# A change to a kernel

A Trainium2 kernel in Tile for eight cores. Each change is traced through the code before it is run; then its result is given, and at the end why.

## The inputs

From the reference program:

~~~python
D_MODEL = 1024
BATCH = 1
SEQ = 256
DEPTH = 2
HEAD_DIM = 64
ATTN_Q_HEADS = 8
ATTN_KV_HEADS = 2
ATTN_GROUP = ATTN_Q_HEADS // ATTN_KV_HEADS
ATTN_WIDTH = ATTN_Q_HEADS * HEAD_DIM
ATTN_KV_WIDTH = ATTN_KV_HEADS * HEAD_DIM
WINDOW = 128
ATTN_BLOCK = 128
RWKV_HEADS = 8
RWKV_WIDTH = RWKV_HEADS * HEAD_DIM
DECAY_LORA = 64
ICLR_LORA = 64
GATE_LORA = 128
RWKV_SIZES = (RWKV_WIDTH, RWKV_WIDTH, RWKV_WIDTH, DECAY_LORA, ICLR_LORA, GATE_LORA)
RWKV_COLS = sum(RWKV_SIZES)
RWKV_LN_EPS = 64e-5
RET_HEADS = 8
RET_WIDTH = RET_HEADS * HEAD_DIM
RET_CHUNK = 128
ROPE_BASE = 10000.0
N_BRANCH = 3
IN_SIZES = (ATTN_WIDTH, ATTN_KV_WIDTH, ATTN_KV_WIDTH, RWKV_COLS,
            RET_WIDTH, RET_WIDTH, RET_WIDTH, RET_WIDTH, N_BRANCH * D_MODEL)
IN_WIDTH = sum(IN_SIZES)
D_FF = -((-8 * D_MODEL) // (3 * 256)) * 256
NORM_EPS = 1e-6
kernel_name = 'hybrid_swa_rwkv7_retention_block'
~~~

The reference program's inputs, by name, type and shape, before any split over the cores:

~~~text
x: bfloat16 [1, 256, 1024]
norm1_g: bfloat16 [2, 1024]
w_in: bfloat16 [2, 1024, 7680]
attn_q_norm_g: bfloat16 [2, 64]
attn_k_norm_g: bfloat16 [2, 64]
attn_sinks: bfloat16 [2, 8]
w_attn_o: bfloat16 [2, 512, 1024]
rwkv_shift_mu: bfloat16 [2, 1792]
rwkv_w0: bfloat16 [2, 512]
rwkv_w2: bfloat16 [2, 64, 512]
rwkv_a0: bfloat16 [2, 512]
rwkv_a2: bfloat16 [2, 64, 512]
rwkv_g2: bfloat16 [2, 128, 512]
rwkv_k_k: bfloat16 [2, 512]
rwkv_k_a: bfloat16 [2, 512]
rwkv_r_k: bfloat16 [2, 8, 64]
rwkv_lnx_g: bfloat16 [2, 512]
rwkv_lnx_b: bfloat16 [2, 512]
w_rwkv_o: bfloat16 [2, 512, 1024]
w_ret_o: bfloat16 [2, 512, 1024]
w_out: bfloat16 [2, 1024, 1024]
norm2_g: bfloat16 [2, 1024]
w_ffn_gate: bfloat16 [2, 1024, 2816]
w_ffn_up: bfloat16 [2, 1024, 2816]
w_ffn_down: bfloat16 [2, 2816, 1024]
~~~

## The kernel

This version passes the check below. Parts that the changes do not touch are left out, as marked.

~~~python
import numpy as np
import ml_dtypes
import concourse.bass as bass
from concourse import mybir
A = mybir.ActivationFunctionType
OP = mybir.AluOpType
AX = mybir.AxisListType
BF = mybir.dt.bfloat16
F32 = mybir.dt.float32
ALL8 = ("core_a", "core_b", "hbm")
GROUPS = [list(range(8))]
L = 2
# ... lines 13 to 23 left out
def _consts():
    i = np.arange(128)
    c = {}
    c["ident"] = np.eye(128)
# ... lines 28 to 32 left out
    for b in (1, 4, 16):
        same = (j[:, None] // (4 * b)) == (j[None, :] // (4 * b))
        lev.append((same & (j[:, None] // b < j[None, :] // b)).astype(np.float64))
    c["lev"] = np.tile(np.concatenate(lev, 1), (2, 1))
    c["idc"] = np.tile(np.eye(64), (2, 2))
# ... lines 38 to 41 left out
    names = ["ident", "mar", "lev", "idc", "nid", "amask"]
# ... lines 43 to 59 left out
def kernel(tc, ins, outs):
    nc = tc.nc
    PE, V, S, G = nc.tensor, nc.vector, nc.scalar, nc.gpsimd
# ... lines 63 to 72 left out
    with es:
# ... lines 74 to 76 left out
        pools = {t: es.enter_context(tc.psum_pool(name=f"p{t}", bufs=b)) for t, b in (("R", 4), ("N", 2), ("B", 2))}
        cnt = [0]
        def sb(shape, dt=BF, tag=None, bufs=None):
            cnt[0] += 1
            kw = {}
            if tag is not None:
                kw["tag"] = tag
            if bufs is not None:
                kw["bufs"] = bufs
            return ap.tile(shape, dt, name=f"t{cnt[0]}", **kw)
        def ps(tag, shape, dt=F32):
            cnt[0] += 1
            return pools[tag].tile(list(shape), dt, name=f"p{tag}{cnt[0]}", tag=tag)
        def mm(o, l, r, start=True, stop=True):
            PE.matmul(o, l, r, start=start, stop=stop)
# ... lines 92 to 104 left out
        ident = idt[:]
        wrm = cp.tile([128, 1], F32, name="wrm")
        V.memset(wrm[:], 0.0)
        S.activation(wrm[:], wrm[:], A.Tanh)
# ... lines 109 to 117 left out
        for r, nme in ((10, "rwkv_w0"), (12, "rwkv_a0"), (14, "rwkv_k_k"), (16, "rwkv_k_a")):
            dmag(out=vrow[r:r + 2, 0:64], in_=ins[nme][:, :])
# ... lines 120 to 124 left out
        for r, nme in ((5, "attn_q_norm_g"), (7, "attn_k_norm_g")):
            dmag(out=vrow2[r:r + 2, 0:64], in_=ins[nme][:, :])
        dmag(out=vrow2[4:5, :], in_=ins["norm1_g"][1:2, bass.ds(pidg * 128, 128)])
        W = []
        def load_front(l, d):
# ... lines 130 to 138 left out
            for nme, k in (("w2", "rwkv_w2"), ("a2", "rwkv_a2")):
                t = d[nme] = wp.tile([128, 64], BF, name=f"{nme}{l}")
                q(out=t[0:64, :], in_=ins[k][l])
                q(out=t[64:128, :], in_=ins[k][l])
        def load_win(l, d):
# ... lines 144 to 150 left out
            d["g2"] = wp.tile([128, 64], BF, name=f"g2{l}")
            dma(out=d["g2"][:], in_=ins["rwkv_g2"][l])
# ... lines 153 to 155 left out
        def load_rest(l, d, after=None):
            def hold(t):
                if after is not None:
                    G.tensor_copy(t[0:1, 0, 0:1], after[0:1, 2:3])
            for b, n in (("wao", "w_attn_o"), ("wto", "w_ret_o"), ("wro", "w_rwkv_o")):
                t = d[b] = wp.tile([128, 8, 128], BF, name=f"{b}{l}")
                src = ins[n][l].rearrange("(h p) c -> p h c", p=64)
                hold(t)
                dma(out=t[0:64], in_=src)
                if n != "w_rwkv_o":
                    dma(out=t[64:128], in_=src)
# ... lines 167 to 182 left out
        for o, nme in ((0, "rwkv_lnx_g"), (64, "rwkv_lnx_b")):
            dma(out=brow[:, :, o:o + 64], in_=ins[nme][:, :].unsqueeze(0))
# ... lines 185 to 205 left out
        pt = ps("N", [128, 8], BF)
        PE.transpose(pt[:], grow[:], ident[0:8, 0:8])
# ... lines 208 to 216 left out
        for k in range(8):
            p = ps("RRRRNNBB"[k], (128, 256), BF)
            for n in range(2):
                PE.transpose(p[:, n * 128:(n + 1) * 128], xn[:, n, k * 128:(k + 1) * 128], ident)
            if k in (2, 4, 6):
                V.tensor_scalar_mul(xTp[0][:, k, 16:272], p[:], gcol[:, k:k + 1])
            else:
                S.activation(xTp[0][:, k, 16:272], p[:], A.Copy, scale=gcol[:, k:k + 1])
            xps.append(p)
        for k in range(8):
            V.scalar_tensor_tensor(xlo[:, k, :], xps[k][:], gcol[:, k:k + 1], xTp[0][:, k, 16:272], OP.mult, OP.subtract)
        for n in range(2):
            S.activation(junk[:], xn[:, n, :], A.Square, accum_out=ss0[:, n:n + 1], scale=1.0 / 32)
        vec = cp.tile([128, 24], F32, name="vec")
        vec2 = cp.tile([128, 9], F32, name="vec2")
# ... lines 232 to 240 left out
        def vec_consts():
            V.tensor_copy(vrow[0:20, 64:128], vrow[0:20, 0:64])
            pt = ps("N", [128, 20], BF)
            PE.transpose(pt[:], vrow[0:20, :], ident[0:20, 0:20])
# ... lines 245 to 247 left out
            V.tensor_scalar(oh[:], vec[:, 16:18], -0.5, 1.0, OP.mult, OP.add)
# ... lines 249 to 254 left out
        def late_consts():
            for l in range(L):
                V.tensor_scalar_mul(rkb[:, l, :], half2[:], vec[:, 18 + l:19 + l])
            pt = ps("N", [128, 9], BF)
            PE.transpose(pt[:], vrow2[:], ident[0:9, 0:9])
            S.copy(vec2[:], pt[:])
            G.tensor_tensor(ggc[:], vec2[:, 5:7], vec2[:, 7:9], OP.mult)
            G.tensor_scalar_mul(ggc[:], ggc[:], 0.125)
            for l in range(L):
                pb_ = ps("N", [128, 129])
                mm(pb_[:], onesb[0:1, :], brow[0:1, l, :])
                t = cp.tile([128, 129], F32, name=f"bb{l}")
                S.copy(t[:], pb_[:])
                bb.append(t)
        xres = cp.tile([128, 256], F32, name="xres0")
        def late_x():
            p = ps("B", (128, 256), BF)
            for n in range(2):
                PE.transpose(p[:, n * 128:(n + 1) * 128], xs_n[:, n, :], ident)
            S.copy(xres[:], p[:])
        def root(ss, eps, w):
            r = sb([128, w], F32, tag=f"rs{w}", bufs=4)
            root_to(r[:], ss, eps)
            return r
# ... lines 279 to 289 stand in the diff
            root_to(r3[:, 1:3], t, 1e-6)
            return r3
        def rows(tag, r3):
            p = ps(tag, [128, 129])
            for n in range(2):
                hn = slice(64 * n, 64 * n + 64)
                mm(p[hn, 1:129], r3[:, 1 + n:2 + n].to_broadcast([128, 64]), identf)
                mm(p[hn, 0:1], r3[:, n:n + 1].to_broadcast([128, 64]), identf[:, 127:128])
            return p
        def rows_all(tag, r3):
            p = ps(tag, [128, 257])
            mm(p[:, 0:1], r3[:, 0:1].to_broadcast([128, 128]), identf[:, 0:1])
            for n in range(2):
                mm(p[:, 1 + 128 * n:129 + 128 * n], r3[:, 1 + n:2 + n].to_broadcast([128, 128]), identf)
            rb = sb([128, 257], F32, tag="rb", bufs=2)
            S.copy(rb[:], p[:])
            return rb
        def rstd_parts(st, r):
            t = sb([128, 1], F32, tag="ssum", bufs=2)
            V.tensor_reduce(t[:], st.rearrange("p r n -> p n r"), axis=AX.X, op=OP.add)
            root_to(r, t[:], 1e-6)
        rstd = rstd_x(ss0[:])
        XO = 16
        PE_ONLY = {mybir.EngineType.PE}
        PE_DVE = {mybir.EngineType.PE, mybir.EngineType.DVE}
        for l in range(L):
            d = W[l]
            xp = xTp[l]
            last = l + 1 == L
            vN = sb([128, 2, 64], BF, tag="vN")
            yo = sb([128, 2, 64], BF, tag="yo")
# ... lines 321 to 327 stand in the diff
                load_rest(1, W[1], rstd)
            def proj_c(p, w, cols):
                for j, c0 in cols:
                    for k in range(8):
# ... lines 332 to 337 stand in the diff
                proj_c(pA, d["wl"], ((0, 0), (1, 64)))
                if l == 0:
                    proj_c(pB, d["wrkv"], ((0, 64),))
                    vec_consts()
                rb2 = rows("R", rstd)
                proj_c(pB, d["wrkv"], ((1, 0), (2, 128)) if l == 0 else ((0, 64), (1, 0), (2, 128)))
                rbs = sb([128, 129], F32, tag="rb2")
                S.copy(rbs[:], rb2[:])
                hs = []
                def mix(p, j, mrow, dt, nme):
                    h, dd = hs[p]
                    z = sb([128, 128], dt, tag=f"z{nme}")
                    V.scalar_tensor_tensor(z[:], dd[:, j, :], vc(mrow + l), h[:, j, 1:129], OP.mult, OP.add)
                    return z
                hA = sb([128, 2, 129], F32, tag="hA")
                dA = sb([128, 2, 128], F32, tag="dA")
                for j in range(2):
                    V.tensor_tensor(hA[:, j, :], pA[:, j, :], rbs[:], OP.mult)
                for j in range(2):
                    V.tensor_tensor(dA[:, j, :], hA[:, j, 0:128], hA[:, j, 1:129], OP.subtract)
                hs.append((hA, dA))
                zw = mix(0, 0, 0, F32, "w")
                tw = sb([128, 128], BF, tag="tw")
                S.activation(tw[:], zw[:], A.Tanh)
# ... lines 362 to 366 left out
                for a, b in ((0, 1), (1, 3)):
                    V.tensor_tensor(dB[:, a:b, :], hB[:, a:b, 0:128], hB[:, a:b, 1:129], OP.subtract)
                hs.append((hB, dB))
                yield 6 if l == 0 else 0
                if l == 0:
                    late_consts()
                pW = ps("R", (128, 2, 128))
# ... lines 374 to 379 left out
                if l == 0:
                    warm("R", 8)
                th = sb([128, 128], F32, tag="thw")
                S.activation(th[:], pW[:, 0, :], A.Tanh, bias=hf[:, 10 + l:11 + l], scale=0.5)
                ta = sb([128, 128], F32, tag="ta")
                S.activation(ta[:], pW[:, 1, :], A.Tanh, bias=hf[:, 12 + l:13 + l], scale=0.5)
                Q = sb([128, 129], F32, tag="Q")
                G.memset(Q[:, 0:1], 0.0)
                V.tensor_tensor_scan(Q[:, 1:129], onesf[:, 0:128], th[:], 0.0, op0=OP.add, op1=OP.add)
# ... lines 389 to 392 left out
                S.activation(Ee[:], Q[:], A.Exp, bias=qb[:, 0:1], scale=-0.5 * DEC)
                S.activation(Ff[:], Q[:], A.Exp, bias=qb[:, 1:2], scale=0.5 * DEC)
                zk = mix(1, 0, 6, F32, "k")
                kn = sb([128, 128], F32, tag="kn")
                S.activation(kn[:], zk[:], A.Copy, scale=ngk[:, l:l + 1])
                sqk = sb([128, 128], BF, tag="sqk")
                S.activation(sqk[:], kn[:], A.Square)
                zr = mix(1, 1, 4, F32, "r")
                u = sb([128, 128], F32, tag="u")
                V.tensor_scalar(u[:], ta[:], hf[:, 16 + l:17 + l], oh[:, l:l + 1], OP.mult, OP.add)
                kna = sb([128, 128], F32, tag="kna")
                V.scalar_tensor_tensor(kna[:], ta[:], 1.0, kn[:], OP.add, OP.mult)
                ar = sb([128, 2, 128], BF, tag="ar")
                bt = sb([128, 128], BF, tag="bt")
                kt = sb([128, 128], BF, tag="kt")
                V.tensor_tensor(ar[:, 0, :], kn[:], Ee[:, 0:128], OP.mult)
                V.scalar_tensor_tensor(bt[:], kna[:], 0.5, Ff[:, 1:129], OP.mult, OP.mult)
                V.tensor_tensor(ar[:, 1, :], zr[:], Ee[:, 1:129], OP.mult)
                kp = sb([128, 128], F32, tag="kp")
                V.tensor_tensor(kp[:], zk[:], u[:], OP.mult)
                V.tensor_tensor(kt[:], kp[:], Ff[:, 1:129], OP.mult)
                zv = mix(1, 2, 8, BF, "v")
                rkk = sb([128, 128], BF, tag="rkk")
                G.tensor_tensor(rkk[:], zr[:], kp[:], OP.mult)
# ... lines 417 to 423 stand in the diff
                nn = sb([128, 2], F32, tag="nn")
                mm(pn[:, 0:2], sqk[:], half2[:])
                V.tensor_scalar(nn[:], pn[:, 0:2], 1e-24, -1.0, OP.max, OP.mult)
                V.reciprocal(nn[:], nn[:])
                mk = cc("mar").rearrange("p (a t) -> p a t", a=2)
                lv = cc("lev").rearrange("p (b t) -> p b t", b=3)
                NL = sb([128, 2, 3, 64], BF, tag="NL")
                pc = [ps("R", (128, 64)) for n in range(2)]
                for hh in range(2):
                    q = slice(64 * hh, 64 * hh + 64)
                    for n in range(2):
                        hn = slice(64 * n, 64 * n + 64)
                        mm(pc[n][q, :], bt[hn, q], ar[hn, 0, q])
                for n in range(2):
                    V.scalar_tensor_tensor(NL[:, n, 0, :], pc[n][:], nn[:, n:n + 1], lv[:, 0, :], OP.mult, OP.mult)
                for n in range(2):
                    V.scalar_tensor_tensor(NL[:, n, 1:3, :], pc[n][:].unsqueeze(1).to_broadcast([128, 2, 64]),
                                           nn[:, n:n + 1], lv[:, 1:3, :], OP.mult, OP.mult)
                idc = cc("idc").rearrange("p (n t) -> p n t", n=2)
                nid = cc("nid")
                BL = [(n, slice(64 * hh, 64 * hh + 64)) for n in range(2) for hh in range(2)]
                kbN = sb([128, 2, 64], BF, tag="kbN")
                Mk = sb([128, 2, 2, 128], BF, tag="Mk")
                Mb = sb([128, 2, 128], BF, tag="Mb")
                N1 = sb([64, 2, 64], BF, tag="N1")
                def scores(p, src, n, a):
                    hn = slice(64 * n, 64 * n + 64)
                    mm(p[0:64], src[hn, 0:64], ar[hn, a, :])
                    mm(p[64:128, :, 64:128], src[hn, 64:128], ar[hn, a, 64:128])
                    mm(p[64:128, :, 0:64], zer[hn, 0:64], ar[hn, a, 0:64])
                def within(n):
                    hn = slice(64 * n, 64 * n + 64)
                    p = ps("R", (128, 2, 128))
                    scores(p[:, 1:2], bt, n, slice(1, 2))
                    mm(p[0:64, 0, 0:64], bt[hn, 0:64], ar[hn, 0, 64:128])
                    V.scalar_tensor_tensor(Mb[:, n], p[:, 1, :], nn[:, n:n + 1], mk[:, 1, :], OP.mult, OP.mult)
                    V.tensor_scalar_mul(N1[:, n], p[0:64, 0, 0:64], nn[0:64, n:n + 1])
                def keys(n):
                    p = ps("R", (128, 2, 128))
                    scores(p, kt, n, slice(0, 2))
                    V.tensor_tensor(Mk[:, n], p[:], mk, OP.mult)
                def small():
                    pv = ps("R", [128, 2, 128], BF)
                    PE.transpose(pv[:, 0, :], zv[:], ident)
                    PE.transpose(pv[:, 1, 0:64], kt[0:64, :], ident[0:64, 0:64])
                    PE.transpose(pv[:, 1, 64:128], bt[0:64, :], ident[0:64, 0:64])
                    S.copy(vN[:].rearrange("p n f -> p (n f)"), pv[:, 0, :])
                    S.copy(kbN[:, 0, :], pv[:, 1, 0:64])
                    S.activation(kbN[:, 1, :], pv[:, 1, 64:128], A.Copy, scale=nn[:, 0:1])
                def bonus():
                    pn = ps("R", [128, 4])
                    mm(pn[:, 2:4], rkk[:], rkb[:, l, :])
# ... lines 476 to 509 stand in the diff
                            mm(p[q, n, :], PT[q, n, :], Wc[q, n, :])
                        Ac = cmp("iA")
                        S.copy(Ac[:], p[:])
# ... lines 513 to 523 stand in the diff
                    V.tensor_copy(Wc[:], p[:])
                    if b < 2:
                        keys(b)
                    if b == 1:
                        bonus()
                Wf = sb([128, 2, 128], BF, tag="Wf")
                G.memset(Wf[64:128, :, 0:64], 0.0)
                for hh in range(2):
# ... lines 532 to 584 stand in the diff
            vv = sb([128, 2, 128], BF, tag="vv")
            srg = sb([128, 2, 64], F32, tag="srg")
# ... lines 587 to 617 stand in the diff
                    pn_ = ps("B", (128, 448))
# ... lines 619 to 629 stand in the diff
                    S.activation(h[:, 128:448], pn_[:, 128:448], A.Copy, scale=rs)
                    G.tensor_copy(vv[:, n, :], h[:, 256:384])
                    ssq = sb([128, 2], F32, tag="ssq", bufs=2)
                    jk = sb([128, 64], F32, tag="jk", bufs=2)
                    S.activation(jk[:], h[:, 0:64], A.Square, accum_out=ssq[:, 0:1], scale=0.125)
                    S.activation(jk[:], h[:, 64:128], A.Square, accum_out=ssq[:, 1:2], scale=0.125)
                    rq = root(ssq[:], 1e-6, 2)
                    qk = sb([128, 2, 64], F32, tag="qk", bufs=2)
                    G.tensor_tensor(qk[:], h[:, 0:128].rearrange("p (a c) -> p a c", a=2),
                                    rq[:].unsqueeze(2).to_broadcast([128, 2, 64]), OP.mult)
                    hr = h[:, 128:256].rearrange("p (a c) -> p a c", a=2)
                    cs_n = cs[:, n * 128:(n + 1) * 128]
                    t1 = sb([128, 2, 64], F32, tag="rt1", bufs=2)
                    t2 = sb([128, 2, 64], F32, tag="rt2", bufs=2)
                    rk2 = sb([128, 2, 64], BF, tag="rk2", bufs=2)
                    G.tensor_tensor(t1[:], hr, cs_n[:, 0:64].unsqueeze(1).to_broadcast([128, 2, 64]), OP.mult)
                    G.tensor_tensor(t2[:, :, 0:32], hr[:, :, 32:64],
                                    cs_n[:, 64:96].unsqueeze(1).to_broadcast([128, 2, 32]), OP.mult)
                    G.tensor_tensor(t2[:, :, 32:64], hr[:, :, 0:32],
                                    cs_n[:, 96:128].unsqueeze(1).to_broadcast([128, 2, 32]), OP.mult)
                    G.tensor_tensor(rk2[:], t1[:], t2[:], OP.add)
                    tr = sb([128, 64], F32, tag="tr", bufs=2)
                    S.activation(tr[:], h[:, 384:448], A.Tanh, scale=0.5)
                    V.scalar_tensor_tensor(srg[:, n, :], tr[:], 1.0, h[:, 384:448], OP.add, OP.mult)
                    qks.append((qk, rk2))
                def tposes(n):
                    qk, rk2 = qks[n]
                    tk = slice(n * 128, (n + 1) * 128)
# ... lines 658 to 761 stand in the diff
            mgt = sb([128, 2, 8, 128], BF, tag="rxA")
            mg = [mgt[:, n] for n in range(2)]
            x1gt = sb([128, 2, 8, 128], BF, tag="x1g")
            x1g = [x1gt[:, n] for n in range(2)]
            s1 = [sb([128, 8, 1], F32, tag=f"s1{n}") for n in range(2)]
            prt = [sb([128, 8, 128], BF, tag=f"prt{n}") for n in range(2)]
            if last:
                xd = [sb([128, 8, 128], BF, tag=f"fin{n}") for n in range(2)]
                s2 = []
            else:
                xd = [xTp[1][:, :, XO + n * 128:XO + n * 128 + 128] for n in range(2)]
                s2 = [sb([128, 8, 1], F32, tag=f"s2{n}") for n in range(2)]
            dsts = [rva[:], rvt[:]] + [t[:] for t in rvr] + mg + x1g + [t[:] for t in s1 + prt + s2] + [t if not last else t[:] for t in xd]
            ag = dict(repeat="R p f -> S p R f")
            with tc.collective(replica_groups=GROUPS, shared_outs=dsts, sems=len(dsts)) as c:
                nsem = [0]
                def send(dst, src, pat=ag):
                    sem = c.sems[nsem[0]]
                    nsem[0] += 1
                    inc = c.remote_dma_broadcast_einops(dst, src, remote_sem=sem, **pat)
                    c.wait_inc(sem, inc, acquire=[dst])
# ... lines 783 to 802 stand in the diff
                        mm(p, d["wro"][0:64, h, :], rvr[n][:, h, :], h == 0, h == 7)
# ... lines 804 to 822 stand in the diff
                        pass
                    for bi, (rv, wn_, j) in enumerate(((rva, "wao", 0), (rvt, "wto", 2))):
                        for n in range(2):
                            p = ps("BN"[n], (128, 128))
                            for h in range(8):
                                mm(p[:], d[wn_][64 * n:64 * n + 64, h, :], rv[64 * n:64 * n + 64, h, :], h == 0, h == 7)
                            V.scalar_tensor_tensor(acc[bi][:, TK[n]], tgs[j][:, TK[n]], 1.0, p[:], OP.add, OP.mult)
                    for n in range(2):
                        V.tensor_tensor(acc[0][:, TK[n]], acc[0][:, TK[n]], acc[1][:, TK[n]], OP.add)
                def send_x(xf, gcol_, dst, sdst):
                    xg = sb([128, 128], BF, tag="xg", bufs=2)
                    V.tensor_scalar_mul(xg[:], xf, vec2[:, gcol_:gcol_ + 1])
                    sq = sb([128, 128], BF, tag="sqx", bufs=2)
                    S.activation(sq[:], xf, A.Square)
                    p = ps("R", [128, 1])
                    mm(p[:], sq[:], mean1[:])
                    st = sb([128, 1], F32, tag="stx", bufs=2)
                    V.tensor_copy(st[:], p[:])
                    send(dst, xg[:])
                    send(sdst, st[:])
                x1 = sb([128, 256], F32, tag="x1")
# ... lines 844 to 846 left out
                G.memset(r3[:, 0:1], 0.0)
                act = [sb([128, 3, 128], BF, tag=f"act{n}") for n in range(2)]
                pgu, rbf, dps = {}, [None, None], [None, None]
                def wout(n):
                    p = warm("BN"[n], 6 if n == 0 else 2)
                    for k in range(8):
                        mm(p, d["wout"][:, k, :], mg[n][:, k, :], k == 0, k == 7)
                    V.scalar_tensor_tensor(x1[:, TK[n]], p, 0.5, xres[:, TK[n]], OP.mult, OP.add)
# ... lines 855 to 859 left out
                def norm2(n):
                    p = ps("R", [128, 128])
                    mm(p[:], r1s[n][:].to_broadcast([128, 128]), identf)
                    rbf[n] = sb([128, 128], F32, tag="rbf", bufs=2)
                    S.copy(rbf[n][:], p[:])
                def gu(n, j):
                    m = 128 if j < 2 else 96
                    for tag, c0 in (("B", 0), ("N", 352)):
                        p = warm(tag, 8 if (n, j, tag) == (0, 0, "B") else 0)[0:m]
# ... lines 869 to 871 left out
                def glu(n, j):
# ... lines 873 to 876 left out
                    S.activation(th[0:m, :], gs[0:m, :], A.Tanh, scale=0.5)
                    us = sb([128, 128], F32, tag="us", bufs=2)
                    V.tensor_tensor(us[0:m, :], pgu[n, j, "N"], rbf[n][0:m, :], OP.mult)
                    V.scalar_tensor_tensor(gs[0:m, :], th[0:m, :], 1.0, gs[0:m, :], OP.add, OP.mult)
                    V.tensor_tensor(act[n][0:m, j, :], gs[0:m, :], us[0:m, :], OP.mult)
                def down(n, j):
                    m = 128 if j < 2 else 96
                    if j == 0:
                        dps[n] = [ps("R", (128, 4, 128)) for _ in range(2)]
# ... lines 886 to 888 left out
                    if j == 2:
                        part = sb([128, 8, 128], BF, tag="sqp", bufs=2)
                        S.copy(part[:, 0:4, :], dps[n][0][:])
                        V.tensor_copy(part[:, 4:8, :], dps[n][1][:])
                        send(prt[n][:], part[:], dict(rearrange="R p S f -> S p R f"))
                def total(n):
                    p = ps("BN"[n], (128, 128))
                    for k in range(8):
                        if last:
                            mm(p[:], prt[n][:, k, :], ident, k == 0, k == 7)
                        else:
                            mm(p[:], ident, prt[n][:, k, :], k == 0, k == 7)
                    if not last:
                        V.scalar_tensor_tensor(x2[:, TK[n]], p[:], 0.5, x1[:, TK[n]], OP.mult, OP.add)
                        send_x(x2[:, TK[n]], 4, xd[n], s2[n][:])
                    else:
                        fo = sb([128, 128], BF, tag="fo", bufs=2)
                        V.scalar_tensor_tensor(fo[:], p[:], 0.5, x1t[:, TK[n]], OP.mult, OP.add)
                        send(xd[n][:], fo[:])
                        (nc.sync if n == 0 else nc.scalar).dma_start(
                            out=out[0, n * 128:(n + 1) * 128, :], in_=xd[n][:].rearrange("p r f -> p (r f)"))
                with tc.manual_schedule(engines=PE_DVE):
# ... lines 911 to 933 left out
                    if last:
                        p = ps("R", (128, 256))
                        for n in range(2):
                            PE.transpose(p[:, TK[n]], x1[:, TK[n]], identf)
                        S.copy(x1t[:], p[:])
# ... lines 939 to 943 left out
                    if not last:
                        warm("N", 7)
# ... lines 946 to 948 left out
~~~

## The check

Each version is built for the chip and then run in the instruction-level simulator with its race detector on. The run must end, and the outputs must be finite and agree with the reference within bounds. A version can fail by a data race, a semaphore race, a deadlock, NaN or inf, wrong values, a read of memory that it has not written, or a refusal by the build. The simulator fills memory that was never written with NaN and refuses most reads of bytes that still belong to an earlier tile. Tile gives a tile its slot at its first write; tiles of one tag take their slots in the order in which the code first writes them, while other ready work may be reordered; a deadlock over slots is found when the kernel is built.

## Change 1, to the kernel above

~~~diff
--- before.py
+++ after.py
@@ -279,11 +279,11 @@
         def root_to(r, ss, eps):
             G.tensor_scalar_add(r, ss, eps)
             G.tensor_tensor(r, r, mhalf[:, 0:r.shape[-1]], op=OP.pow)
-        def warm(tag, n):
+        def warm(tag, n, w=128):
             p = ps(tag, (128, 512))
             for _ in range(n):
                 mm(p[:, 256:512], ident, onesw[:])
-            return p[:, 0:128]
+            return p[:, 0:w]
         def rstd_x(t):
             r3 = sb([128, 3], F32, tag="r3", bufs=2)
             G.memset(r3[:, 0:1], 0.0)
@@ -321,7 +321,6 @@
             GG = sb([128, 2, 64], F32, tag="GG")
             HH = sb([128, 2, 64], F32, tag="HH")
             bon = sb([128, 2], F32, tag="bon")
-            py = [None, None]
             rbl = []
             GAP = 2
             if l == 1:
@@ -332,6 +331,11 @@
                         for n in range(2):
                             mm(p[64 * n:64 * n + 64, j, :], w[:, k, c0:c0 + 64],
                                xp[:, k, XO - 1 + 128 * n:XO + 128 + 128 * n], k == 0, k == 7)
+            need = [0]
+            def stp():
+                p = warm("R", need[0], 256)
+                need[0] = 0
+                return p
             def rwkv():
                 pA = ps("R", (128, 2, 129))
                 pB = ps("R", (128, 3, 129))
@@ -417,7 +421,7 @@
                 sc = sb([128, 2], F32, tag="sc")
                 G.tensor_copy(sc[64:128, 1:2], Ee[0:64, 128:129])
                 G.tensor_tensor(sc[64:128, 0:1], sc[64:128, 1:2], Ff[64:128, 0:1], OP.mult)
-                yield 2 if l == 0 else 18
+                yield 2 if l == 0 else 17
                 if l == 0:
                     warm("R", 8)
                 pn = ps("R", [128, 4])
@@ -476,34 +480,36 @@
                     V.tensor_copy(bon[:], pn[:, 2:4])
                 def cmp(nme, bufs=2):
                     return sb([128, 2, 64], BF, tag=nme, bufs=bufs)
+                def c2(p):
+                    return p[:, 0:128].rearrange("p (n t) -> p n t", n=2)
                 Wc = Vc = None
                 for b in range(3):
                     N_ = NL[:, :, b, :]
-                    yield 1
-                    p = ps("R", (128, 2, 64))
+                    yield GAP
+                    p = c2(stp())
                     for n, q in BL:
                         mm(p[q, n, :], N_[q, n, :], nid[q, :] if b == 0 else Vc[q, n, :])
                     PT = cmp("iPT")
                     if b == 0:
-                        V.tensor_tensor(PT[:], idc, p[:], OP.subtract)
+                        V.tensor_tensor(PT[:], idc, p, OP.subtract)
                         X = N_
                         Ac = cmp("iA")
                         G.tensor_tensor(Ac[:], NL[:, :, 0, :], idc, OP.add)
                         small()
                     else:
-                        V.tensor_tensor(PT[:], p[:], idc, OP.add)
+                        V.tensor_tensor(PT[:], p, idc, OP.add)
                         p = ps("R", (128, 2, 64))
                         for n, q in BL:
                             mm(p[q, n, :], Vc[q, n, :], N_[q, n, :])
                         X = cmp("iX")
                         S.copy(X[:], p[:])
                     yield GAP
-                    p = ps("R", (128, 2, 64))
+                    p = c2(stp())
                     for n, q in BL:
                         mm(p[q, n, :], X[q, n, :], PT[q, n, :], True, False)
                         mm(p[q, n, :], X[q, n, :], nid[q, :], False, True)
                     Q_ = cmp("iQ")
-                    V.tensor_tensor(Q_[:], p[:], idc, OP.add)
+                    V.tensor_tensor(Q_[:], p, idc, OP.add)
                     if b > 0:
                         p = ps("R", (128, 2, 64))
                         for n, q in BL:
@@ -513,11 +519,11 @@
                     if b < 2:
                         within(b)
                     yield GAP
-                    p = ps("R", (128, 2, 64))
+                    p = c2(stp())
                     for n, q in BL:
                         mm(p[q, n, :], Ac[q, n, :], Q_[q, n, :])
                     Vc, Wc = cmp("iV"), cmp("iW")
-                    S.copy(Vc[:], p[:])
+                    S.copy(Vc[:], p)
                     p = ps("R", (128, 2, 64))
                     for n, q in BL:
                         mm(p[q, n, :], Q_[q, n, :], Ac[q, n, :])
@@ -532,53 +538,60 @@
                     q = slice(64 * hh, 64 * hh + 64)
                     G.tensor_copy(Wf[q, :, q], Wc[q, :, :])
                 yield GAP
-                p = ps("R", (128, 2, 2, 64))
+                p = c2(stp())
                 for n in range(2):
-                    mm(p[64:128, 0, n, :], N1[:, n, :], Vc[0:64, n, :])
+                    mm(p[64:128, n, :], N1[:, n, :], Vc[0:64, n, :])
                 HT = cmp("iX")
-                V.tensor_copy(HT[64:128], p[64:128, 0])
+                V.tensor_copy(HT[64:128], p[64:128])
                 p = ps("R", [128, 64])
                 mm(p[:], Mk[:, 0, 0, :], vN[:, 0, :])
                 rh = sb([128, 64], BF, tag="rh", bufs=2)
                 S.copy(rh[:], p[:])
                 yield GAP
-                p = ps("R", (128, 2, 2, 64))
+                p = c2(stp())
                 for n in range(2):
-                    mm(p[0:64, 0, n, :], HT[64:128, n, :], Wc[64:128, n, :])
-                V.tensor_copy(Wf[0:64, :, 64:128], p[0:64, 0])
+                    mm(p[0:64, n, :], HT[64:128, n, :], Wc[64:128, n, :])
+                V.tensor_copy(Wf[0:64, :, 64:128], p[0:64])
                 yield GAP
-                p = ps("R", [128, 64])
-                mm(p[:], Wf[:, 0, :], rh[:])
+                p = stp()[:, 0:64]
+                mm(p, Wf[:, 0, :], rh[:])
                 sa0 = sb([128, 64], BF, tag="sa", bufs=2)
-                V.tensor_copy(sa0[:], p[:])
-                p = ps("R", [128, 64])
-                mm(p[64:128, :], kbN[:, 0, :], vN[:, 0, :], True, False)
+                V.tensor_copy(sa0[:], p)
                 yield GAP
-                mm(p[64:128, :], kbN[:, 1, :], sa0[:], False, True)
+                p = stp()[:, 0:64]
+                mm(p[64:128], kbN[:, 0, :], vN[:, 0, :], True, False)
+                mm(p[64:128], kbN[:, 1, :], sa0[:], False, True)
                 Sp = sb([128, 64], BF, tag="Sp")
-                V.tensor_scalar_mul(Sp[64:128, :], p[64:128, :], sc[64:128, 0:1])
+                V.tensor_scalar_mul(Sp[64:128, :], p[64:128], sc[64:128, 0:1])
                 y = ps("R", [128, 64])
                 mm(y[:], Mk[:, 0, 1, :], vN[:, 0, :], True, False)
                 mm(y[:], Mb[:, 0, :], sa0[:], False, True)
-                py[0] = y
-                p = ps("R", [128, 64])
-                mm(p[:], Mk[:, 1, 0, :], vN[:, 1, :], True, False)
+                n0 = stat_y(y)
                 yield GAP
-                mm(p[:], ar[64:128, 0, :], Sp[64:128, :], False, True)
+                p = stp()[:, 0:64]
+                mm(p, Mk[:, 1, 0, :], vN[:, 1, :], True, False)
+                mm(p, ar[64:128, 0, :], Sp[64:128, :], False, True)
                 rh = sb([128, 64], BF, tag="rh", bufs=2)
-                V.tensor_copy(rh[:], p[:])
-                y = ps("R", [128, 64])
-                mm(y[:], Mk[:, 1, 1, :], vN[:, 1, :], True, False)
-                mm(y[:], ar[64:128, 1, :], Sp[64:128, :], False, False)
+                V.tensor_copy(rh[:], p)
+                y1 = ps("R", [128, 64])
+                mm(y1[:], Mk[:, 1, 1, :], vN[:, 1, :], True, False)
+                mm(y1[:], ar[64:128, 1, :], Sp[64:128, :], False, False)
                 yield GAP
-                p = ps("R", [128, 64])
-                mm(p[:], Wf[:, 1, :], rh[:])
+                p = stp()[:, 0:64]
+                mm(p, Wf[:, 1, :], rh[:])
                 sa1 = sb([128, 64], BF, tag="sa", bufs=2)
-                V.tensor_copy(sa1[:], p[:])
+                V.tensor_copy(sa1[:], p)
+                norm_y(0, y, *n0)
                 yield GAP
-                mm(y[:], Mb[:, 1, :], sa1[:], False, True)
-                py[1] = y
+                stp()
+                mm(y1[:], Mb[:, 1, :], sa1[:], False, True)
+                n1 = stat_y(y1)
                 yield GAP
+                send_y(0)
+                yield GAP
+                yield GAP
+                norm_y(1, y1, *n1)
+                send_y(1)
             qT = sb([64, 256], F32, tag="qT")
             kT = sb([64, 256], F32, tag="kT")
             rqk = sb([64, 2, 256], BF, tag="rqk")
@@ -587,31 +600,35 @@
             oN = sb([128, 2, 64], BF, tag="oN")
             rN = sb([128, 2, 64], BF, tag="rN")
             tgs = [sb([128, 256], BF, tag=f"tg{j}") for j in range(3)]
-            snd = {}
             def gates(j):
                 p = ps("B", (128, 256))
                 for k in range(8):
                     mm(p[:], d["wg"][:, k, j * 128:(j + 1) * 128], xp[:, k, XO:XO + 256], k == 0, k == 7)
-                    yield
+                    yield 256
                 g = sb([128, 256], F32, tag="gsc", bufs=2)
                 V.tensor_tensor(g[:], p[:], rbl[0][:, 1:257], OP.mult)
                 S.activation(tgs[j][:], g[:], A.Tanh, scale=0.5)
             def others():
                 rb = rows_all("N", rstd)
                 rbl.append(rb)
-                yield
+                yield 700
                 pG = ps("N", (128, 257))
                 for k in range(8):
                     mm(pG[:], d["wl"][:, k, 128:256], xp[:, k, XO - 1:XO + 256], k == 0, k == 7)
-                    yield
+                    yield 257
                 hg = sb([128, 257], F32, tag="hg")
-                V.tensor_tensor(hg[:], pG[:], rb[:], OP.mult)
                 dgd = sb([128, 256], F32, tag="dgd")
-                V.tensor_tensor(dgd[:], hg[:, 0:256], hg[:, 1:257], OP.subtract)
-                V.scalar_tensor_tensor(dgd[:], dgd[:], vec2[:, l:l + 1], hg[:, 1:257], OP.mult, OP.add)
                 tg = sb([128, 256], BF, tag="tg")
-                S.activation(tg[:], dgd[:], A.Tanh, scale=0.5)
-                V.tensor_scalar(tg[:], tg[:], 0.5, 0.5, OP.mult, OP.add)
+                def gd(i):
+                    if i == 0:
+                        V.tensor_tensor(hg[:], pG[:], rb[:], OP.mult)
+                    elif i == 1:
+                        V.tensor_tensor(dgd[:], hg[:, 0:256], hg[:, 1:257], OP.subtract)
+                    elif i == 2:
+                        V.scalar_tensor_tensor(dgd[:], dgd[:], vec2[:, l:l + 1], hg[:, 1:257], OP.mult, OP.add)
+                        S.activation(tg[:], dgd[:], A.Tanh, scale=0.5)
+                    else:
+                        V.tensor_scalar(tg[:], tg[:], 0.5, 0.5, OP.mult, OP.add)
                 bbl = bb[l]
                 qks = []
                 for n in range(2):
@@ -619,11 +636,13 @@
                     tk = slice(n * 128, (n + 1) * 128)
                     for k in range(8):
                         mm(pn_[:], xp[:, k, XO + n * 128:XO + n * 128 + 128], d["wn"][:, k, :], k == 0, l > 0 and k == 7)
-                        yield
+                        if n == 1 and k % 2 == 1:
+                            gd(k // 2)
+                        yield 448
                     for k in range(8 if l == 0 else 0):
                         mm(pn_[:, 0:128], xlo[:, k, tk], d["wn"][:, k, 0:128], False, k == 7)
                         if k % 4 == 3:
-                            yield
+                            yield 512
                     rs = rstd[:, 1 + n:2 + n]
                     h = sb([128, 448], F32, tag="hN", bufs=2)
                     S.activation(h[:, 0:128], pn_[:, 0:128], A.Copy, scale=rs)
@@ -658,104 +677,106 @@
                     pT = ps("N", [64, 2, 128], F32)
                     for a in range(2):
                         PE.transpose(pT[:, a, :], qk[:, a, :], identf)
+                    pT2 = ps("N", [64, 2, 128], BF)
+                    for a in range(2):
+                        PE.transpose(pT2[:, a, :], rk2[:, a, :], ident)
                     S.copy(qT[:, tk], pT[:, 0, :])
                     S.activation(kT[:, tk], pT[:, 1, :], A.Copy, scale=ggc[0:64, l:l + 1])
-                    pT = ps("N", [64, 2, 128], BF)
-                    for a in range(2):
-                        PE.transpose(pT[:, a, :], rk2[:, a, :], ident)
-                    V.tensor_copy(rqk[:, :, tk], pT[:])
+                    yield 1200
+                    V.tensor_copy(rqk[:, :, tk], pT2[:])
+                P = [sb([128, 256], BF, tag="P", bufs=2) for _ in range(2)]
+                sums = [sb([128, 2], F32, tag="sums", bufs=2) for _ in range(2)]
+                den = [sb([128, 1], F32, tag="den", bufs=2) for _ in range(2)]
+                PT = [sb([128, 2, 128], BF, tag="PT", bufs=2) for _ in range(2)]
                 def attn_scores(n):
                     kw = 128 * (n + 1)
                     ps_ = ps("B", (128, kw))
                     mm(ps_[:], qT[:, n * 128:(n + 1) * 128], kT[:, 0:kw], True, False)
                     mm(ps_[:], ident, cc("amask")[:, 256 - kw:256], False, True)
+                    yield 700
                     mx = sb([128, 1], F32, tag="mx", bufs=2)
                     V.reduce_max(mx[:], ps_[:], axis=AX.X)
                     nm = sb([128, 1], F32, tag="nm", bufs=2)
                     V.tensor_scalar(nm[:], mx[:], bbl[:, 128:129], -1.0, OP.max, OP.mult)
-                    P = sb([128, 256], BF, tag="P", bufs=2)
-                    sums = sb([128, 2], F32, tag="sums", bufs=2)
-                    S.activation(P[:, 0:kw], ps_[:], A.Exp, bias=nm[:], accum_out=sums[:, 0:1])
-                    S.activation(sums[:, 1:2], bbl[:, 128:129], A.Exp, bias=nm[:])
-                    den = sb([128, 1], F32, tag="den", bufs=2)
-                    V.tensor_tensor(den[:], sums[:, 0:1], sums[:, 1:2], OP.add)
-                    V.reciprocal(den[:], den[:])
-                    return P, den
-                def attn_pt(n, P):
+                    S.activation(P[n][:, 0:kw], ps_[:], A.Exp, bias=nm[:], accum_out=sums[n][:, 0:1])
+                    S.activation(sums[n][:, 1:2], bbl[:, 128:129], A.Exp, bias=nm[:])
+                def attn_pt(n):
                     pT = ps("N", [128, 2, 128], BF)
-                    PT = sb([128, 2, 128], BF, tag="PT", bufs=2)
                     for j in range(n + 1):
-                        PE.transpose(pT[:, j, :], P[:, j * 128:(j + 1) * 128], ident)
-                    S.copy(PT[:, 0:n + 1, :], pT[:, 0:n + 1, :])
-                    return PT
-                def attn_out(n, PT, den):
+                        PE.transpose(pT[:, j, :], P[n][:, j * 128:(j + 1) * 128], ident)
+                    S.copy(PT[n][:, 0:n + 1, :], pT[:, 0:n + 1, :])
+                    V.tensor_tensor(den[n][:], sums[n][:, 0:1], sums[n][:, 1:2], OP.add)
+                    V.reciprocal(den[n][:], den[n][:])
+                    yield 200
+                def attn_out(n):
                     po = ps("N", [128, 64])
                     for j in range(n + 1):
-                        mm(po[:], PT[:, j, :], vv[:, j, 0:64], j == 0, j == n)
-                    S.activation(oN[:, n, :], po[:], A.Copy, scale=den[:])
+                        mm(po[:], PT[n][:, j, :], vv[:, j, 0:64], j == 0, j == n)
+                    S.activation(oN[:, n, :], po[:], A.Copy, scale=den[n][:])
+                    yield 128
                 sT = sb([128, 2, 256], BF, tag="sT")
                 def ret_scores(j):
                     ps_ = ps("N", (128, 256))
                     w = 256 - 128 * j
                     mm(ps_[:, 0:w], rqk[:, 1, j * 128:(j + 1) * 128], rqk[:, 0, j * 128:256])
+                    yield 128
                     V.tensor_tensor(sT[:, j, 0:w], ps_[:, 0:w], dmt[:, 0:w], OP.mult)
-                g0, g2 = gates(0), gates(2)
-                def take(g, n):
-                    for _ in range(n):
-                        if next(g, 0) != 0:
-                            yield
-                yield from take(g0, 4)
-                tposes(0)
-                yield
-                yield from take(g0, 5)
-                pg = ps("N", [128, 2, 64])
-                for n in range(2):
-                    mm(pg[:, n, :], tg[:, n * 128:(n + 1) * 128], d["g2"][:])
-                gsb = sb([128, 2, 64], F32, tag="gsb")
-                S.copy(gsb[:], pg[:])
-                tposes(1)
-                yield
-                P0 = attn_scores(0)
-                yield
-                ret_scores(0)
-                yield
-                ret_scores(1)
-                yield
-                P1 = attn_scores(1)
-                yield
-                PT0 = attn_pt(0, P0[0])
-                yield
-                yield from take(g2, 5)
-                for n in range(2):
-                    G.tensor_tensor(GG[:, n, :], gsb[:, n, :], bbl[:, 0:64], OP.mult)
-                    V.scalar_tensor_tensor(HH[:, n, :], vN[:, n, :], bon[:, n:n + 1], bbl[:, 64:128], OP.mult, OP.add)
-                G.tensor_tensor(HH[:], HH[:], gsb[:], OP.mult)
-                yield from take(g2, 2)
-                PT1 = attn_pt(1, P1[0])
-                attn_out(0, PT0, P0[1])
-                yield
                 ro = sb([128, 2, 64], F32, tag="ro")
                 rss = sb([128, 2], F32, tag="rss")
-                for n in range(2):
+                def ret_out(n):
                     po = ps("N", [128, 64])
                     for j in range(n + 1):
                         mm(po[:], sT[:, j, (n - j) * 128:(n - j + 1) * 128], vv[:, j, 64:128], j == 0, j == n)
                     S.copy(ro[:, n, :], po[:])
                     jk = sb([128, 64], F32, tag="jk", bufs=2)
                     S.activation(jk[:], ro[:, n, :], A.Square, accum_out=rss[:, n:n + 1], scale=0.25)
-                rrh = root(rss[:], 4e-6, 2)
-                for n in range(2):
-                    V.scalar_tensor_tensor(rN[:, n, :], ro[:, n, :], rrh[:, n:n + 1], srg[:, n, :], OP.mult, OP.mult)
-                attn_out(1, PT1, P1[1])
-                yield
-                yield from take(g2, 2)
-                for nme, src in (("a", oN), ("t", rN)):
+                    yield 128
+                def send_t(nme, src, dst):
                     p = ps("N", [128, 128], BF)
                     for n in range(2):
                         PE.transpose(p[64 * n:64 * n + 64, :], src[:, n, :], ident)
-                    t = snd[nme] = sb([128, 128], BF, tag=f"snd{nme}")
+                    t = sb([128, 128], BF, tag=f"snd{nme}")
                     S.copy(t[:], p[:])
-                    yield
+                    send(dst, t[:])
+                    yield 128
+                g0, g2 = gates(0), gates(2)
+                def take(g, n):
+                    for _ in range(n):
+                        w = next(g, 0)
+                        if w:
+                            yield w
+                yield from take(g0, 3)
+                yield from tposes(0)
+                yield from take(g0, 6)
+                yield from tposes(1)
+                pg = ps("N", [128, 2, 64])
+                for n in range(2):
+                    mm(pg[:, n, :], tg[:, n * 128:(n + 1) * 128], d["g2"][:])
+                gsb = sb([128, 2, 64], F32, tag="gsb")
+                S.copy(gsb[:], pg[:])
+                yield from attn_scores(0)
+                for n in range(2):
+                    G.tensor_tensor(GG[:, n, :], gsb[:, n, :], bbl[:, 0:64], OP.mult)
+                    V.scalar_tensor_tensor(HH[:, n, :], vN[:, n, :], bon[:, n:n + 1], bbl[:, 64:128], OP.mult, OP.add)
+                G.tensor_tensor(HH[:], HH[:], gsb[:], OP.mult)
+                yield from ret_scores(0)
+                yield from ret_scores(1)
+                yield from attn_scores(1)
+                yield from ret_out(0)
+                yield from ret_out(1)
+                rrh = root(rss[:], 4e-6, 2)
+                yield from attn_pt(0)
+                yield from take(g2, 1)
+                yield from attn_out(0)
+                yield from attn_pt(1)
+                for n in range(2):
+                    V.scalar_tensor_tensor(rN[:, n, :], ro[:, n, :], rrh[:, n:n + 1], srg[:, n, :], OP.mult, OP.mult)
+                yield from take(g2, 2)
+                yield from attn_out(1)
+                yield from send_t("t", rN, rvt[:])
+                yield from take(g2, 1)
+                yield from send_t("a", oN, rva[:])
+                yield from take(g2, 5)
             rva = sb([128, 8, 128], BF, tag="rva")
             rvt = sb([128, 8, 128], BF, tag="rvt")
             rvr = [sb([64, 8, 128], BF, tag=f"rvr{n}") for n in range(2)]
@@ -783,20 +804,22 @@
                 TK = [slice(n * 128, (n + 1) * 128) for n in range(2)]
                 acc = [sb([128, 256], F32, tag=f"acc{i}") for i in range(3)]
                 mix = sb([128, 256], BF, tag="mix")
-                def norm_y(n):
+                def stat_y(y):
                     st = sb([128, 6], F32, tag="st", bufs=2)
                     mv = sb([128, 2], F32, tag="mv", bufs=2)
-                    V.bn_stats(st[:], py[n][:])
+                    V.bn_stats(st[:], y[:])
                     V.bn_aggr(mv[:], st[:])
-                    yr = root(mv[:, 1:2], 64e-5, 1)
+                    return mv, root(mv[:, 1:2], 64e-5, 1)
+                def norm_y(n, y, mv, yr):
                     tt = sb([128, 64], F32, tag="ytt", bufs=2)
-                    V.scalar_tensor_tensor(tt[:], py[n][:], mv[:, 0:1], GG[:, n, :], OP.subtract, OP.mult)
+                    V.scalar_tensor_tensor(tt[:], y[:], mv[:, 0:1], GG[:, n, :], OP.subtract, OP.mult)
                     V.scalar_tensor_tensor(yo[:, n, :], tt[:], yr[:], HH[:, n, :], OP.mult, OP.add)
+                def send_y(n):
                     p = ps("R", [64, 128], BF)
                     PE.transpose(p[:], yo[:, n, :], ident)
                     t = sb([64, 128], BF, tag="sndr", bufs=2)
                     S.copy(t[:], p[:])
-                    return t
+                    send(rvr[n][:], t[:])
                 def oproj(n):
                     p = ps("BN"[n], (128, 128))[:]
                     for h in range(8):
@@ -804,19 +827,15 @@
                     V.scalar_tensor_tensor(acc[2][:, TK[n]], tgs[1][:, TK[n]], 1.0, p, OP.add, OP.mult)
                     V.tensor_tensor(mix[:, TK[n]], acc[0][:, TK[n]], acc[2][:, TK[n]], OP.add)
                     send(mg[n], mix[:, TK[n]])
-                with tc.manual_schedule(engines=PE_ONLY):
+                with tc.manual_schedule(engines=PE_DVE):
                     o = others()
                     for gap in rwkv():
+                        cols = 0
                         for _ in range(gap):
-                            next(o, None)
+                            cols += next(o, 0)
+                        need[0] = max(0, 700 - cols) // 256 if gap == GAP else 0
                     for _ in o:
                         pass
-                    send(rva[:], snd["a"][:])
-                    send(rvt[:], snd["t"][:])
-                    t = norm_y(0)
-                    send(rvr[0][:], t[:])
-                    t = norm_y(1)
-                    send(rvr[1][:], t[:])
                     if l == 0:
                         late_x()
                     for _ in gates(1):
~~~

### Trace

1. The hunks in order.
 - `warm` gains `w`, so it can return `p[:, 0:w]` of its (128, 512) F32 tile.
 - `py` goes. `need` and `stp()` arrive, with `stp()` allocating through `warm("R", need[0], 256)`.
 - Layer 1's pause of 18 becomes 17.
 - In the `b` loop, the first `yield 1` becomes `yield GAP`, and chain tiles of tag R become `c2(stp())`, [128, 2, 64].
 - The tail of `rwkv()` uses `stp()`. It now calls `stat_y`, `norm_y` and `send_y` inside the generator.
 - `gates` and `others` yield column counts. The `hg`/`dgd`/`tg` chain is split into `gd(i)`.
 - `tposes`, `attn_*` and `ret_*` become generators. `P`, `sums`, `den` and `PT` become lists of two, and `send_t` sends from inside `others`.
 - `norm_y(n)` is split into three functions.
 - The driver uses PE_DVE, sums columns and sets `need[0]`; the sends after the drain are gone.

2. `warm`/`stp`. The warm matmul writes columns 256:512 of the bank with `start=True`; the chain then writes columns 0:128 or 0:64. The Trainium skill's PSUM page says a `first_mm` matmul clears the bits of the whole bank over the quadrants it writes. Does a warm matmul fall inside an open group? `stp()` issues all its warm matmuls before the first chain matmul of that tile, and PE is in code order. In the X group, `True, False` is followed directly by `False, True` for the same block. This closes.

3. Views. `c2` gives [128, 2, 64], and `idc` has that shape. `p[64:128, n, :]` is 64x64, `HT[64:128]` is [64, 2, 64], and `Wf[0:64, :, 64:128]` is [64, 2, 64]. For Sp, `p[64:128]` of [128, 64] matches `Sp[64:128, :]`. Each DVE operation here has one PSUM tensor input. With `need[0] == 0` the tile is first written by the chain matmul itself; the bare `stp()` before `Mb[:, 1, :]` then never takes a slot. Shapes close.

4. R slots (4). After `y` is written come the `rh` step tile, `y1` and the `sa1` step tile: four live at most. `norm_y(0, y, *n0)`, the last reader of `y`, is emitted before the next `stp()`. The other two step tiles are read by `V.tensor_copy` at their own step. No slot cycle appears.

5. N and B slots (2 each). `pT` and `pT2` are both live in `tposes`; ScalarE frees the first and the DVE copy after `yield 1200` frees the second. Until that copy, `others` allocates no further N tile. `pG` is now read at n == 1, k == 1 and no N tile of `others` lies between. In `others`, B holds projection, gate and attention tiles, and each one's reads are traced before the next one is first written. Closes.

6. Yield values. `cols += next(o, 0)` needs numbers. The printed yields are 700, 257, 448, 512, 1200, 256, 128 and 200, and `take` passes `w` on only when it is nonzero. Closes.

7. Sends. Four sends (t, a, r0, r1) replace four, each taking the next `c.sems`, in an order fixed by trace on every core. `send_x` and `oproj` follow later. The count holds.

8. Moved reads. `norm_y(0)` reads `GG[:, 0, :]` and `HH[:, 0, :]`. In the old driver this ran after `for _ in o: pass`, so `others` had already written both. Now it runs in the middle of `rwkv()`. Has `others` reached the `GG`/`HH` lines by then? The number of `next` calls decides.

9. `others` in layer 0, counting the `next` call that ends at each yield:
 - #1 is `rows_all`; #2 to #9 are the eight `pG` matmuls.
 - #10 to #17 are n = 0, followed by two xlo yields, #18 and #19.
 - #20 to #27 are n = 1, followed by #28 and #29.
 - `take(g0, 3)` is #30 to #32; `tposes(0)` is #33.
 - `take(g0, 6)` has five yields left, #34 to #38; its sixth request runs the tail of `gates` without yielding.
 - `tposes(1)` is #39. `attn_scores(0)` reaches its `yield 700` at #40.
 - The rest of `attn_scores(0)`, then `G.tensor_tensor(GG[:, n, :], ...)` and the `HH` lines, run inside #41, which ends in `ret_scores(0)`.

10. `rwkv()` in layer 0. `yield 6` brings the total to 6 and `yield 2` to 8. The `b` loop has three `yield GAP` per trip with `GAP = 2`: 14 after b = 0, 20 after b = 1, 26 after b = 2. The tail follows: 28 before HT, 30 before the `Wf` copy, 32 before sa0, 34 before Sp and `y`, 36 before `rh`/`y1`, 38 before `sa1`. The `sa1` segment contains `norm_y(0, y, *n0)`. So 38 calls have been made and the 41st writes `GG` and `HH`.

11. Could the total be off by a boundary? A call numbered k runs the code before the k-th yield. After 38 calls `others` is suspended in the last `g0` yield. `tposes(1)`, the `pg` matmuls and `gsb` have not been traced, so neither `GG` nor `HH` of layer 0 has a writer. The gap is three calls. Lines 362 to 366, 374 to 379 and 389 to 392 of `rwkv()` are left out; only a pause of at least three calls hidden there would alter this. No printed line suggests one.

12. Layer 1. It lacks the four xlo yields, so `GG`/`HH` come at #37. `rwkv()` gives 0, 17, then 35 after the loop and 47 at `norm_y(0)`. The order holds there. `bon` is written in the b = 1 segment, at 17 + 12 = 29, before #37, and `vN` earlier at b = 0. In layer 0 `bon` appears at 20, also ahead of #41. So the reads by `HH` are fine; only layer 0's reads of `GG` and `HH` come too early.

13. What the early read does. `V.scalar_tensor_tensor(tt[:], y[:], mv[:, 0:1], GG[:, n, :], ...)` is traced with no earlier write to layer 0's `GG`, so Tile has no producer for it to wait on. The tile takes its slot at its first write, which comes later. PE_DVE keeps DVE in code order, and the GpSimd write to `GG` follows in trace. The read therefore concerns bytes never written. `HH` in the next line has the same fault.

14. Remaining places. `mv` and `yr` of n = 0 are written by `stat_y(y)` two segments before use. `yo[:, 0, :]` is written by `norm_y(0)` before `send_y(0)`. `sums`, `den`, `P` and `PT` are first written in index order, two slots each. `hg`, `dgd` and `tg` are written by `gd(0)` to `gd(3)` at k = 1, 3, 5, 7, before `pg`. All close.

15. Weighing. Slots, views, sends and bit state close. The early read of `GG` and `HH` in layer 0 is fixed by trace order on every schedule and is the first fault met. It should appear as a read of memory never written. NaN is a lesser form of the same fault, and a build deadlock over the unslotted tile is a smaller possibility. The left-out lines of `rwkv()` keep a small chance of a pass.

Verdict before the run: it reads memory that it has not written, or goes out of bounds (chance of passing: 12 in 100).

### Result

The version read memory that it had not written, or went out of bounds.

~~~text
concourse.bass_interp.WorkerFailure: Worker process crashed during simulation: 1 (exit code 1), 2 (exit code 1), 3 (exit code 1), 4 (exit code 1), 5 (exit code 1), 6 (exit code 1), 7 (exit code 1), 8 (exit code 1)
Worker 1 raised RuntimeError: Attempt to read data for sbuf tensor t16_310 (id: 62) accessed memory that's uninitialized
(The other workers' errors are in this exception's `raised`, and on stderr.)
~~~

## Trying a fix

Steps 10 and 11 found it: layer 0 makes 38 calls before `norm_y(0)`, while call 41 writes `GG` and `HH`. The uninitialized `t16_310` is likely `GG`, read first. Pausing for 6 at `yield 2` gives 42 calls and keeps the early sends.

~~~diff
--- before.py
+++ after.py
@@ -422,5 +422,5 @@
                 G.tensor_copy(sc[64:128, 1:2], Ee[0:64, 128:129])
                 G.tensor_tensor(sc[64:128, 0:1], sc[64:128, 1:2], Ff[64:128, 0:1], OP.mult)
-                yield 2 if l == 0 else 17
+                yield 6 if l == 0 else 17
                 if l == 0:
                     warm("R", 8)
~~~

Layer 0 now reaches 12 calls before the `b` loop and 42 before `norm_y(0)`, past call 41. `bon` is written after 24 calls, and `bb` and `vec2` are still filled after call 6, so the reads of `others` stay ordered. Layer 1 keeps its 17. New risk lies in the PE and DVE order that shifts by four calls, where a new slot cycle could arise, and in a race that the first fault hid. Chance of passing: 82 in 100.

The patched version passed the check.

The pass bears out the count: 42 calls now precede `norm_y(0)`, so call 41 has written `GG` and `HH`. The patch cures the fault, though a pause of 5 would do by the printed yields; layer 0's later interleaving shifts by four calls. The order still rests on a count. That `t16_310` is `GG` rests on the order of the reads: `HH` is read by an operation that takes `tt`, which the read of `GG` makes. The number in the name cannot be checked, since lines before it are left out. The patched version was not run on a chip.

## Why change 1 failed

The rule comes from the code and the refused read: for most reads, `norm_y`'s reads of `GG` and `HH` among them, a tile must be written in program order before it is read. Before the change, `norm_y(0)` followed `for _ in o: pass`, which ran the writers of `GG` and `HH` first. On a chip the harm would be real by the code: `yo` would be formed from whatever bytes lie there (not run).

The trace in hindsight. Steps 9 to 11 decided it and hold: the recount agrees with "The gap is three calls". Step 12's layer 1 figures, call 37 against 47, also hold. The result settles step 15's doubt between an unwritten read, NaN and a build deadlock: the build succeeded and the read was refused. It also makes a pause of three or more calls hidden in the left-out lines of `rwkv()`, the reservation in step 11, unlikely. Step 13's `HH` read is the same fault, and the patched version orders it too.

To carry over. When a consumer moves from after a generator's full drain into an interleaved generator, count the driver's calls before it in each layer against the call that writes its operands. Layer 0's extra yields can break an order that layer 1 keeps.
